# A change to a kernel

A Trainium2 kernel in raw Bass for eight cores. Each change is traced through the code before it is run; then its result is given, and at the end why.

## The reference

~~~python
import jax, jax.numpy as jnp
from jax import lax
import numpy as np
D_MODEL = 1024
BATCH = 4
SEQ = 4096
DEPTH = 2
PLE_DIM = 256
POOL_WINDOWS = (2, 4, 8, 16)
N_POOL_GROUPS = 4
POOL_WIDTH = D_MODEL
POOL_GROUP_DIM = POOL_WIDTH // N_POOL_GROUPS
SGU_WIDTH = D_MODEL
SGU_CHUNK = 128
SGU_GROUPS = 8
SGU_GROUP_DIM = SGU_WIDTH // SGU_GROUPS
N_BRANCH = 2
IN_WIDTH = POOL_WIDTH + 2 * SGU_WIDTH + N_BRANCH * D_MODEL
D_FF = 4 * D_MODEL
EPS = 1e-6
kernel_name = "hybrid_pool_sgu_gated_block"
def rmsnorm(x, g):
    xf = x.astype(jnp.float32)
    y = xf * lax.rsqrt(jnp.mean(xf * xf, axis=-1, keepdims=True) + EPS)
    return (y * g.astype(jnp.float32)).astype(x.dtype)
def layernorm(x, g, b):
    xf = x.astype(jnp.float32)
    mu = jnp.mean(xf, axis=-1, keepdims=True)
    xc = xf - mu
    y = xc * lax.rsqrt(jnp.mean(xc * xc, axis=-1, keepdims=True) + EPS)
    return (y * g.astype(jnp.float32) + b.astype(jnp.float32)).astype(x.dtype)
def pool_mixer(z, pool_w, pool_scale):
    B, S, _ = z.shape
    zf = z.astype(jnp.float32).reshape(B, S, N_POOL_GROUPS, POOL_GROUP_DIM)
    c = jnp.cumsum(zf, axis=1)
    t = jnp.arange(S)
    outs = []
    for gi, w in enumerate(POOL_WINDOWS):
        cg = c[:, :, gi]
        lagged = jnp.pad(cg, ((0, 0), (w, 0), (0, 0)))[:, :S]
        cnt = jnp.minimum(t + 1, w).astype(jnp.float32)[None, :, None]
        outs.append((cg - lagged) / cnt)
    pooled = (jnp.stack(outs, axis=2) - zf).astype(z.dtype)
    mixed = jnp.einsum('bsgc,gcd->bsgd', pooled, pool_w)
    return mixed.reshape(B, S, POOL_WIDTH) * pool_scale
def sgu_mixer(u, v, ln_g, ln_b, w_s, b_s):
    B, S, _ = v.shape
    n_chunks = S // SGU_CHUNK
    vn = layernorm(v, ln_g, ln_b).reshape(B, n_chunks, SGU_CHUNK, SGU_GROUPS, SGU_GROUP_DIM)
    causal = jnp.tril(jnp.ones((SGU_CHUNK, SGU_CHUNK), dtype=bool))
    ws = jnp.where(causal[None], w_s, jnp.zeros_like(w_s))
    mixed = jnp.einsum('hts,bcshd->bcthd', ws, vn) + b_s.T[None, None, :, :, None]
    return u * mixed.reshape(B, S, SGU_WIDTH)
def setup_inputs(seed: int = 0) -> dict:
    key = jax.random.key(seed)
    ks = jax.random.split(key, 24)
    def nrm(k, shape, scale):
        return jax.random.normal(k, shape, jnp.float32) * scale
    def gain(k, shape):
        return 1.0 + 0.05 * jax.random.normal(k, shape, jnp.float32)
    L, D = DEPTH, D_MODEL
    return {
        "x": nrm(ks[0], (BATCH, SEQ, D), 1.0),
        "p": nrm(ks[1], (DEPTH, BATCH, SEQ, PLE_DIM), 1.0),
        "pre_mix_g": gain(ks[2], (L, D)),
        "w_in": nrm(ks[3], (L, D, IN_WIDTH), D ** -0.5),
        "b_in": nrm(ks[4], (L, IN_WIDTH), 0.02),
        "pool_w": nrm(ks[5], (L, N_POOL_GROUPS, POOL_GROUP_DIM, POOL_GROUP_DIM), POOL_GROUP_DIM ** -0.5),
        "pool_scale": gain(ks[6], (L, POOL_WIDTH)),
        "sgu_ln_g": gain(ks[7], (L, SGU_WIDTH)),
        "sgu_ln_b": nrm(ks[8], (L, SGU_WIDTH), 0.02),
        "sgu_w_s": nrm(ks[9], (L, SGU_GROUPS, SGU_CHUNK, SGU_CHUNK), SGU_CHUNK ** -0.5),
        "sgu_b_s": 1.0 + 0.1 * jax.random.normal(ks[10], (L, SGU_GROUPS, SGU_CHUNK), jnp.float32),
        "w_pa": nrm(ks[11], (L, POOL_WIDTH, D), POOL_WIDTH ** -0.5),
        "w_pb": nrm(ks[12], (L, SGU_WIDTH, D), SGU_WIDTH ** -0.5),
        "w_o": nrm(ks[13], (L, D, D), D ** -0.5),
        "post_mix_g": gain(ks[14], (L, D)),
        "pre_ffn_g": gain(ks[15], (L, D)),
        "w_ff1": nrm(ks[16], (L, D, D_FF), D ** -0.5),
        "w_ff2": nrm(ks[17], (L, D_FF, D), D_FF ** -0.5),
        "post_ffn_g": gain(ks[18], (L, D)),
        "w_ple_gate": nrm(ks[19], (L, D, D), D ** -0.5),
        "w_ple_proj": nrm(ks[20], (L, PLE_DIM, D), PLE_DIM ** -0.5),
        "post_ple_g": gain(ks[21], (L, D)),
    }
def reference(x, p, pre_mix_g, w_in, b_in, pool_w, pool_scale, sgu_ln_g, sgu_ln_b, sgu_w_s,
              sgu_b_s, w_pa, w_pb, w_o, post_mix_g, pre_ffn_g, w_ff1, w_ff2, post_ffn_g,
              w_ple_gate, w_ple_proj, post_ple_g):
    B, S, D = x.shape
    for i in range(DEPTH):
        h = rmsnorm(x, pre_mix_g[i])
        proj = h @ w_in[i] + b_in[i]
        z = proj[..., :POOL_WIDTH]
        uv = jax.nn.gelu(proj[..., POOL_WIDTH:POOL_WIDTH + 2 * SGU_WIDTH])
        gates = jax.nn.sigmoid(proj[..., POOL_WIDTH + 2 * SGU_WIDTH:]).reshape(B, S, N_BRANCH, D)
        u, v = uv[..., :SGU_WIDTH], uv[..., SGU_WIDTH:]
        ya = pool_mixer(z, pool_w[i], pool_scale[i]) @ w_pa[i]
        yb = sgu_mixer(u, v, sgu_ln_g[i], sgu_ln_b[i], sgu_w_s[i], sgu_b_s[i]) @ w_pb[i]
        merged = gates[:, :, 0] * ya + gates[:, :, 1] * yb
        x = x + rmsnorm(merged @ w_o[i], post_mix_g[i])
        h = rmsnorm(x, pre_ffn_g[i])
        f = jnp.square(jax.nn.relu(h @ w_ff1[i])) @ w_ff2[i]
        x = x + rmsnorm(f, post_ffn_g[i])
        gate = jax.nn.sigmoid(x @ w_ple_gate[i])
        e = p[i] @ w_ple_proj[i]
        x = x + rmsnorm(gate * e, post_ple_g[i])
    return x
~~~

## The kernel

This version passes the check below. Parts that the changes do not touch are left out, as marked.

~~~python
import numpy as np
import concourse.bass as bass
import concourse.mybir as mybir
from contextlib import ExitStack
from concourse.bass_utils import run_bass_kernel_spmd
F32 = mybir.dt.float32
BF16 = mybir.dt.bfloat16
AF = mybir.ActivationFunctionType
ALU = mybir.AluOpType
D = 1024
L = 2
NCORES = 8
OWN = 2048
HALO = 128
NTOK = OWN + HALO
TT = 512
NTILE = 4
OWN0 = 32
COLS = OWN0 + TT
EPS = 1e-6
NBLK = 36
NCONST = L * 96 + 128 + 80
NWBUF = 4
BLK = 4096
SHORT_POOLW, SHORT_PROJ = 10, 34
V_PREMIX, V_POSTMIX, V_PREFFN, V_POSTFFN, V_POSTPLE, V_PSCALE, V_LNG, V_LNB = range(8)
POOL_WINDOWS = (2, 4, 8, 16)
SHORT_BLKS = (SHORT_POOLW, SHORT_PROJ)
SEM_NS = 90.0
TABLE_NS = 1300.0
HOLD_NS = 400.0
SWITCH_NS = 2500.0
ROUNDS = 8
NS_COL = 0.417
class Res:
    __slots__ = ("w", "rs", "const")
    def __init__(self, const=False):
        self.w = None
        self.rs = []
        self.const = const
class Op:
    __slots__ = ("i", "eng", "fns", "ns", "deps", "sem", "inc", "table", "nominal", "late", "tok", "users",
                 "left", "ready", "end", "due")
    def __init__(self, i, eng, fns, ns, deps, sem, inc, table, nominal, late):
        self.i, self.eng, self.fns, self.ns, self.deps = i, eng, fns, ns, deps
        self.sem, self.inc, self.table, self.nominal, self.late = sem, inc, table, nominal, late
        self.tok = None
        self.users = []
        self.left = 0
        self.ready = 0.0
        self.end = 0.0
        self.due = 0.0
class Prog:
    ENG = ("pe", "act", "dve", "pool", "sp")
    FREE = ("act", "dve")
    def __init__(self):
        self.ops = []
        self.semh = {}
        self.clock = 0.0
        self.spans = []
        self.q = {k: [] for k in self.ENG}
    def add_sem(self, key, handle):
        self.semh[key] = handle
    def _record(self, eng, fns, ns, reads, writes, sem, inc, table=None, late=0.0):
        deps = set()
        for r in reads:
# ... lines 67 to 83 left out
    def op(self, eng, ns, fn, reads=(), writes=(), table=None, late=0.0):
        return self._record(eng, [fn], ns, reads, writes, eng, 1, table, late)
    def group(self, fns, ns, reads=(), writes=()):
        return self._record("pe", fns, ns, reads, writes, "pe", 1)
    def dma(self, eng, sem, fn, ns, reads=(), writes=()):
        return self._record(eng, [fn], ns, reads, writes, sem, 16)
    def _links(self):
        for o in self.ops:
            o.users = []
        for o in self.ops:
            for d in o.deps:
                d.users.append(o)
# ... lines 96 to 187 left out
        def may(o):
            if o.table is None or o.table == table:
                return o.ready
            return max(o.ready, table_end + HOLD_NS)
# ... lines 192 to 248 left out
    def build(self, final_eng, final):
# ... lines 250 to 255 left out
        for k in self.ENG:
            seen = {}
            q = self.q[k]
            for o in order[k]:
                self._waits(k, o.deps, seen, q)
                q.extend(o.fns[:-1])
                s = self.semh[o.sem]
                q.append(lambda e, fn=o.fns[-1], s=s, n=o.inc: fn(e).then_inc(s, n))
            if k == final_eng:
                self._waits(k, final, seen, q)
    def _waits(self, k, deps, seen, q):
        need = {}
        for d in deps:
            key, val = d.tok
            if key == "pe" and k == "pe":
                continue
            if seen.get(key, 0) >= val:
                continue
            if need.get(key, 0) < val:
                need[key] = val
        for key, val in need.items():
            seen[key] = val
            s = self.semh[key]
            q.append(lambda e, s=s, val=val: e.wait_ge(s, val))
def R(n, const=False):
    return [Res(const) for _ in range(n)]
def act_ns(n, psum, ptrs=0):
    return (136.0 if psum else 190.0) + 0.833 * n + 93.0 * ptrs
def dve_ns(n, psum, rate=1.0):
    return (115.0 if psum else 185.0) + 1.042 * n / rate
def build_nc():
    nc = bass.Bass("TRN2", target_bir_lowering=False)
    xT = nc.dram_tensor("xT", [128, 8, NTOK], F32, kind="ExternalInput").ap()
    pT = nc.dram_tensor("pT", [L, 128, 2, NTOK], F32, kind="ExternalInput").ap()
    wst = nc.dram_tensor("wst", [L, NBLK, 128, BLK], F32, kind="ExternalInput").ap()
    cpack_d = nc.dram_tensor("cpack", [128, NCONST], F32, kind="ExternalInput").ap()
    bvrow_d = nc.dram_tensor("bvrow", [2, L * 1024], F32, kind="ExternalInput").ap()
    wsT_d = nc.dram_tensor("wsT", [128, L * 1024], F32, kind="ExternalInput").ap()
    bsbc_d = nc.dram_tensor("bsbc", [128, L * 1024], F32, kind="ExternalInput").ap()
    outT = nc.dram_tensor("outT", [128, 8, OWN], F32, kind="ExternalOutput").ap()
    P = Prog()
    with ExitStack() as es:
        def sb(name, shape, dt):
            return es.enter_context(nc.sbuf_tensor(name, shape, dt))
        WB = sb("WB", [128, NWBUF, BLK], BF16)
        BF = sb("BF", [128, 1024], F32)
        WSB = sb("WSB", [128, 1024], BF16)
        VB2 = sb("VB2", [2, L * 1024], BF16)
        CPACK = sb("CPACK", [128, NCONST], F32)
        CV = CPACK[:, 0:L * 64]
        BIN = CPACK[:, L * 64:L * 96]
        CM = CPACK[:, L * 96:L * 96 + 128]
        PC = CPACK[:, L * 96 + 128:NCONST]
        ONEB = sb("ONEB", [128, 128], BF16)
        ONEF = sb("ONEF", [128, 128], F32)
        EPSC = sb("EPSC", [128, 1], F32)
        EPSD = sb("EPSD", [128, 1], F32)
        TMP = sb("TMP", [128, 3, 528], F32)
        S1 = sb("S1", [128, COLS], F32)
        S2 = sb("S2", [128, COLS], F32)
        ZH = sb("ZH", [128, L, 8, 16], F32)
        T16 = sb("T16", [128, 16], F32)
        ST = sb("ST", [128, 2, 2, 6], F32)
        MVA = sb("MVA", [128, 2, 5, 2], F32)
        RSTD = sb("RSTD", [128, 2, 5], F32)
        NMR = sb("NMR", [128, 2, 5], F32)
        PS = es.enter_context(nc.psum_tensor("PS", [128, 8, 512], F32))
        for key in Prog.ENG + ("cst", "bv", "ws", "bs", "xh", "f0", "f1", "f2", "f3") + tuple("w%d" % i for i in range(NWBUF)):
            P.add_sem(key, es.enter_context(nc.semaphore("s_" + key)))
        rW, rPS, rTMP, rST = R(NWBUF), R(8), R(3), R(2)
        rBF, rWSB, rVB2, rS1, rS2, rT16 = (Res() for _ in range(6))
        rZH = [R(8) for _ in range(L)]
        rC, rOne = Res(), Res()
        rRSTD, rNMR = Res(), Res()
        class Stream:
            def __init__(self, s):
                self.s = s
                n = "AB"[s]
                self.xoff = 16 if s == 0 else 32
                self.X = sb("X" + n, [128, 8, COLS - self.xoff], F32)
                self.rX = R(8)
                self.off, self.U, self.rU, self.cb = [], [], [], []
                for i in range(7):
                    off = (0 if i in (0, 6) else 16) if s == 0 else 32
                    self.off.append(off)
                    self.rU.append(R(8))
                    self.cb.append((COLS - off) * 2)
                both = sb("U56" + n, [128, 8 * (2 * COLS - self.off[5] - self.off[6])], BF16)
                w5 = 8 * (COLS - self.off[5])
                for i in range(7):
                    if i == 5:
                        self.U.append(both[:, 0:w5])
                    elif i == 6:
                        self.U.append(both[:, w5:w5 + 8 * (COLS - self.off[6])])
                    else:
                        self.U.append(sb("U%d%s" % (i, n), [128, 8 * (COLS - self.off[i])], BF16)[:, :])
                self.RB = sb("RB" + n, [128, COLS - self.xoff], F32)
                self.rRB = Res()
# ... lines 354 to 358 left out
                for key in ("x", "o", "p", "e0", "e1"):
                    P.add_sem(key + n, es.enter_context(nc.semaphore("s_" + key + n)))
            def u(self, i, c, a, b):
                w = COLS - self.off[i]
                o = self.off[i]
                return self.U[i][:, c * w + a - o: c * w + b - o]
            def rr(self, i, b0, b1):
                cb = self.cb[i]
                return self.rU[i][b0 // cb: (b1 - 1) // cb + 1]
            def flat(self, i, b0, n, dt=F32):
                ap = self.U[i][:, b0 // 2: b0 // 2 + n * (2 if dt == F32 else 1)]
                return ap.bitcast(F32) if dt == F32 else ap
            def f(self, units, c, a, b, nch=1):
# ... lines 372 to 377 left out
                if nch == 1:
                    return ap[:, q, a - o: b - o], res
                return ap[:, q:q + nch, a - o: b - o], res
            def x(self, c, a, b):
                return self.X[:, c, a - self.xoff: b - self.xoff]
            def rb(self, a, b):
                return self.RB[:, a - self.xoff: b - self.xoff]
        SA, SB = Stream(0), Stream(1)
# ... lines 386 to 388 left out
        STREAMS = (SA, SB)
        psn = [0]
        def banks(n):
            b = psn[0]
            if b + n > 8:
                b = 0
            psn[0] = (b + n) % 8
            return list(range(b, b + n))
        tmn = [0]
        def tmp():
            t = tmn[0]
            tmn[0] = (t + 1) % 3
            return t
        def blocks(a, b):
            n = b - a
            if n <= 512:
                return [(a, n)]
            h = n // 2
            return [(a, h), (a + h, h)]
        def ps(bks, cbl):
            w = cbl[0][1]
            if len(bks) == 1:
                return PS[:, bks[0], 0:w]
            return PS[:, bks[0]:bks[0] + 2, 0:w]
        def sv(ap, cbl):
            return ap if len(cbl) == 1 else ap.rearrange("p (b w) -> p b w", b=2)
        stream = [(l, j) for _ in range(NTILE // 2) for l in range(L) for j in range(NBLK)]
        wstate = {"issued": 0, "cons": 0}
        def w_issue(behind=()):
            i = wstate["issued"]
            if i >= len(stream):
                return
            l, j = stream[i]
            b = i % NWBUF
            n = 2048 if j in SHORT_BLKS else BLK
            P.dma("pool", "w%d" % b,
                  lambda e: e.dma_start(out=WB[:, b, 0:n], in_=wst[l, j, :, 0:n]), 1.6 * n, reads=list(behind), writes=[rW[b]])
            wstate["issued"] += 1
        def w_take(n):
            i = wstate["cons"]
            wstate["cons"] += n
            return [(i + j) % NWBUF for j in range(n)]
        def cv(l, vi, c):
            col = (l * 8 + vi) * 8 + c
            return CV[:, col:col + 1]
        P.dma("sp", "cst", lambda e: e.dma_start(out=CPACK[:], in_=cpack_d), 700.0, writes=[rC])
        P.op("dve", 100.0, lambda e: e.memset(ONEB[:], 1.0), writes=[rOne])
        P.op("dve", 100.0, lambda e: e.memset(ONEF[:], 1.0), writes=[rOne])
        P.op("dve", 100.0, lambda e: e.memset(EPSC[:], EPS), writes=[rOne])
        P.op("act", 200.0, lambda e: e.activation(out=EPSD[:], in_=EPSC[:], func=AF.Ln), reads=[rOne], writes=[Res()], table="ln")
        rC.const = rOne.const = True
        XH = SA.flat(5, 0, 1024).rearrange("p (c t) -> p c t", c=8)
        rXH = SA.rr(5, 0, 4096)
        HH = SA.flat(2, 4224, 1024, BF16).rearrange("p (c t) -> p c t", c=8)
        rHH = SA.rr(2, 4224, 6272)
        SQH = SA.flat(3, 2112, 1024, BF16).rearrange("p (c t) -> p c t", c=8)
        rSQH = SA.rr(3, 2112, 4160)
        RBH = SA.flat(3, 4224, 128)
        rRBH = SA.rr(3, 4224, 4736)
        NTH = SA.flat(1, 4224, 1024, BF16)
        rNTH = SA.rr(1, 4224, 6272)
        VTH = SA.flat(4, 4224, 1024)
        rVTH = SA.rr(4, 4224, 8320)
        def load_x(S, t):
            a = OWN0 if t else 16
            c0 = HALO + t * TT - (OWN0 - a)
            n = COLS - a
            P.dma("sp", "xA" if S.s == 0 else "xB", lambda e: e.dma_start(
                out=S.X[:, :, a - S.xoff: COLS - S.xoff], in_=xT[:, :, c0:c0 + n]), 12000.0, writes=S.rX)
        def load_first():
            for d in range(4):
# ... lines 460 to 467 left out
        def load_x_early(S, t):
            c0 = HALO + t * TT
            for h in range(2):
                i = 5 + h
                o = S.off[i]
                ap = S.U[i][:, :].bitcast(F32).rearrange("p (c t) -> p c t", c=4)
                P.dma("sp", "e%d" % h + "AB"[S.s], lambda e, h=h, ap=ap, o=o: e.dma_start(
                    out=ap[:, :, OWN0 - o: COLS - o], in_=xT[:, 4 * h:4 * h + 4, c0:c0 + TT]), 6000.0, writes=S.rU[i])
# ... lines 476 to 514 left out
        def tail_ones(sq, rsq, cbl):
            bks = banks(len(cbl))
            for dc in range(8):
                fns = [lambda e, bk=bk, dc=dc, c0=c0, w=w: e.matmul(
                    PS[:, bk, 0:w], ONEB[:], sq(dc, c0, c0 + w), start=(dc == 0), stop=(dc == 7))
                    for bk, (c0, w) in zip(bks, cbl)]
                P.group(fns, sum(w for _, w in cbl) * NS_COL, reads=[rOne] + rsq(dc), writes=[rPS[bk] for bk in bks])
            return bks
        def rsqrt_of(dst, rdst, bks, cbl):
            n = sum(w for _, w in cbl)
            P.op("act", act_ns(n, True, 1), lambda e: e.activation(
                out=sv(dst, cbl), in_=ps(bks, cbl), func=AF.Ln, bias=EPSC[:, 0:1], scale=1.0 / D),
                reads=[rPS[bk] for bk in bks] + [rOne], writes=[rdst], table="ln")
            P.op("act", act_ns(n, False), lambda e: e.activation(out=dst, in_=dst, func=AF.Exp, scale=-0.5),
                 reads=[rdst], writes=[rdst], table="ln")
        class Pass:
            def __init__(self, S, st, l):
                self.S, self.l = S, l
                self.t = 2 * st + S.s
# ... lines 534 to 541 left out
            def sq(self, dc, a, b):
                return self.S.u(1, dc, a, b)
            def rsq(self, dc):
                return [self.S.rU[1][dc]]
            def xin(self, dc, a, b):
                if self.early:
                    return self.S.f((5, 6), dc, a, b)
                return self.S.x(dc, a, b), [self.S.rX[dc]]
            def premix_squares(self):
                a, b = (16, COLS) if self.halo else (OWN0, COLS)
                for dc in range(8):
                    xi, rx = self.xin(dc, a, b)
                    P.op("act", act_ns(b - a, False), lambda e, dc=dc, xi=xi: e.activation(
                        out=self.sq(dc, a, b), in_=xi, func=AF.Square), reads=rx, writes=self.rsq(dc))
# ... lines 556 to 566 left out
            def halo_norm(self):
# ... lines 568 to 581 left out
                P.op("dve", dve_ns(128, False), lambda e: e.tensor_copy(out=h3[:, :, 0:16], in_=HH[:, :, 96:112]),
                     reads=rHH, writes=S.rU[0])
            def fm(self, b, rhs, rrhs, nk, evac, cbl=None, fis=range(4), kstride=512, kouter=False, perk=False,
                   after=None):
                cbl = cbl or self.cbs
                n = sum(w for _, w in cbl)
                fis = list(fis)
                def mm(bk, k, fi, c0, w):
                    return lambda e: e.matmul(PS[:, bk, 0:w], WB[:, b, k * kstride + fi * 128: k * kstride + (fi + 1) * 128],
                                              rhs(k, c0, c0 + w), start=(k == 0), stop=(k == nk - 1))
                if kouter:
                    per = 4 // len(cbl)
                    for s0 in range(0, len(fis), per):
                        sub = fis[s0:s0 + per]
                        bkm = {fi: banks(len(cbl)) for fi in sub}
                        allb = [rPS[bk] for fi in sub for bk in bkm[fi]]
                        for k in range(nk):
                            fns = [mm(bkm[fi][ci], k, fi, c0, w) for fi in sub for ci, (c0, w) in enumerate(cbl)]
                            P.group(fns, n * len(sub) * NS_COL, reads=[rW[b]] + rrhs(k), writes=allb)
                            if k % 2 and k < nk - 1:
                                yield
                        for fi in sub:
                            evac(fi, bkm[fi])
                        yield
                    return
                for idx, fi in enumerate(fis):
                    bks = banks(len(cbl))
                    wr = [rPS[bk] for bk in bks]
                    step = 1 if (perk and idx == 0) else 8
                    for k0 in range(0, nk, step):
                        ks = range(k0, k0 + step)
                        fns = [mm(bks[ci], k, fi, c0, w) for k in ks for ci, (c0, w) in enumerate(cbl)]
                        P.group(fns, n * step * NS_COL, reads=[rW[b]] + [r for k in ks for r in rrhs(k)], writes=wr)
                        if k0 + step < nk and (k0 + step) % 8 == 0:
                            yield
                    evac(fi, bks)
                    if after is not None:
                        after(fi)
                    yield
            def h(self, k, a, b):
                return self.S.u(0, k, a, b)
            def rh(self, k):
                return [self.S.rU[0][k]]
            def z_half(self, b, half):
                S = self.S
                def evac(fi, bks):
                    slot = S.zn % S.zslots
                    S.zn += 1
                    w = COLS - S.zoff
                    b0 = slot * w * 4
                    self.pool_chunk(half * 4 + fi, S.flat(6, b0, w), S.rr(6, b0, b0 + w * 4), bks)
                yield from self.fm(b, self.h, self.rh, 8, evac, cbl=self.zcbs)
                w_done(S)
# ... lines 635 to 675 left out
            def vt(self, c):
                S = self.S
                i, b0 = (5, c * 4096) if c < 2 else (6, (c - 2) * 4096)
                return S.flat(i, b0, 1024), S.rr(i, b0, b0 + 4096)
            def chunks(self):
                return ([-1] if (self.halo and self.l == 0) else []) + [0, 1, 2, 3]
            def v_stage(self, bs):
                S, l = self.S, self.l
                for c in self.chunks():
# ... lines 685 to 714 left out
            def v_normed(self):
                S = self.S
                for c in self.chunks():
# ... lines 718 to 722 left out
                    P.op("act", act_ns(1024, False, 2), lambda e, c=c, src=src, dst=dst: e.activation(
                        out=dst, in_=src, func=AF.Identity, scale=S.RSTD[:, c + 1:c + 2], bias=S.NMR[:, c + 1:c + 2]),
                        reads=rs + [rRSTD, rNMR], writes=rd)
            def in_half(self, b, unit, func, table, bcol, half, after=None):
                S, l = self.S, self.l
                x0, x1 = self.r
                def evac(fi, bks):
                    fc = half * 4 + fi
                    col = l * 32 + bcol + fc
                    P.op("act", act_ns(self.n, True, 1), lambda e: e.activation(
                        out=sv(S.u(unit, fc, x0, x1), self.cbs), in_=ps(bks, self.cbs), func=func,
                        bias=BIN[:, col:col + 1]), reads=[rPS[bk] for bk in bks] + [rC], writes=[S.rU[unit][fc]],
                        table=table)
                yield from self.fm(b, self.h, self.rh, 8, evac, kouter=(unit == 3 and half == 0), after=after)
                w_done(S)
            def u_half(self, b, half):
                return self.in_half(b, 3, AF.Gelu_apprx_tanh, "gelu", 8, half)
            def ga_half(self, b, half):
                return self.in_half(b, 4, AF.Sigmoid, "sigmoid", 16, half)
            def gb_half(self, b, half):
                return self.in_half(b, 5, AF.Sigmoid, "sigmoid", 24, half,
                                    after=lambda fi: self.sgu_head(half * 4 + fi))
            def sgu_gate(self, h, src, rs, a, b):
                S, l = self.S, self.l
                tb = tmp()
                n = b - a
                bf = BF[:, h * 128:(h + 1) * 128]
                if n == 512:
                    out = TMP[:, tb, 0:n].rearrange("p (a t) -> p a t", a=4)
                    in0 = src.rearrange("p (a t) -> p a t", a=4)
                    in1 = bf.unsqueeze(1).broadcast_to([128, 4, 128])
                else:
                    out, in0, in1 = TMP[:, tb, 0:n], src, bf[:, 128 - n:128]
                P.op("dve", dve_ns(n, True), lambda e: e.scalar_tensor_tensor(
                    out=out, in0=in0, scalar=cv(l, V_LNG, h), in1=in1, op0=ALU.mult, op1=ALU.add),
                    reads=rs + [rC, rBF], writes=[rTMP[tb]])
                P.op("dve", dve_ns(n, False), lambda e: e.tensor_tensor(
                    out=S.u(3, h, a, b), in0=TMP[:, tb, 0:n], in1=S.u(3, h, a, b), op=ALU.mult),
                    reads=[rTMP[tb], S.rU[3][h]], writes=[S.rU[3][h]])
            def sgu_halo(self):
                bk = banks(1)[0]
                fns = [lambda e, h=h: e.matmul(
                    PS[:, bk, h * 16:(h + 1) * 16], NTH[:, h * 128:(h + 1) * 128],
                    WSB[:, h * 128 + 112:(h + 1) * 128], start=True, stop=True) for h in range(8)]
                P.group(fns, 600.0, reads=rNTH + [rWSB], writes=[rPS[bk]])
                for h in range(8):
                    self.sgu_gate(h, PS[:, bk, h * 16:(h + 1) * 16], [rPS[bk]], 16, 32)
            def sgu_head(self, h):
                S = self.S
                bk = banks(1)[0]
                fns = [lambda e, c=c: e.matmul(
                    PS[:, bk, c * 128:(c + 1) * 128], S.flat(2, c * 2048 + h * 256, 128, BF16),
                    WSB[:, h * 128:(h + 1) * 128], start=True, stop=True) for c in range(4)]
                P.group(fns, 512 * NS_COL, reads=S.rU[2] + [rWSB], writes=[rPS[bk]])
                self.sgu_gate(h, PS[:, bk, 0:512], [rPS[bk]], OWN0, COLS)
            def pm_stage(self, b4):
                S, l = self.S, self.l
                a, b = self.r
                for gi in range(8):
                    g, dh = gi // 2, gi % 2
                    bks = banks(len(self.cbs))
                    fns = []
                    for cc in range(2):
                        for bk, (c0, w) in zip(bks, self.cbs):
                            o0 = (g * 2 + cc) * 256 + dh * 128
                            fns.append(lambda e, bk=bk, o0=o0, g=g, cc=cc, c0=c0, w=w: e.matmul(
                                PS[:, bk, 0:w], WB[:, b4, o0:o0 + 128], S.u(1, 2 * g + cc, c0, c0 + w),
                                start=(cc == 0), stop=(cc == 1)))
                    P.group(fns, 2 * self.n * NS_COL, reads=[rW[b4], S.rU[1][2 * g], S.rU[1][2 * g + 1]],
                            writes=[rPS[bk] for bk in bks])
                    rp = [rPS[bk] for bk in bks]
                    out = sv(S.u(0, gi, a, b), self.cbs)
                    if gi % 2 == 0:
                        P.op("dve", dve_ns(self.n, True), lambda e, bks=bks, gi=gi, out=out: e.tensor_scalar(
                            out=out, in0=ps(bks, self.cbs), scalar1=cv(l, V_PSCALE, gi), scalar2=None, op0=ALU.mult),
                            reads=rp + [rC], writes=[S.rU[0][gi]])
                    else:
                        P.op("act", act_ns(self.n, True, 1), lambda e, bks=bks, gi=gi, out=out: e.activation(
                            out=out, in_=ps(bks, self.cbs), func=AF.Identity, scale=cv(l, V_PSCALE, gi)),
                            reads=rp + [rC], writes=[S.rU[0][gi]])
                    if gi % 4 == 3:
                        yield
                w_done(S)
            def pa_half(self, blk, half):
                S = self.S
                a, b = self.r
                def evac(fi, bks):
                    oc = half * 4 + fi
                    ga = sv(S.u(4, oc, a, b), self.cbs)
                    P.op("dve", dve_ns(self.n, True), lambda e: e.tensor_tensor(
                        out=ga, in0=ps(bks, self.cbs), in1=ga, op=ALU.mult),
                        reads=[rPS[bk] for bk in bks] + [S.rU[4][oc]], writes=[S.rU[4][oc]])
                yield from self.fm(blk, self.h, self.rh, 8, evac, perk=(half == 0))
                w_done(S)
            def pb_half(self, blk, half):
                S = self.S
                a, b = self.r
                def evac(fi, bks):
                    oc = half * 4 + fi
                    gb = S.u(5, oc, a, b)
                    P.op("dve", dve_ns(self.n, True), lambda e: e.tensor_tensor(
                        out=sv(gb, self.cbs), in0=ps(bks, self.cbs), in1=sv(gb, self.cbs), op=ALU.mult),
                        reads=[rPS[bk] for bk in bks] + [S.rU[5][oc]], writes=[S.rU[5][oc]])
                    P.op("dve", dve_ns(self.n, False, 2), lambda e: e.tensor_tensor(
                        out=gb, in0=gb, in1=S.u(4, oc, a, b), op=ALU.add),
                        reads=[S.rU[5][oc], S.rU[4][oc]], writes=[S.rU[5][oc]])
                yield from self.fm(blk, lambda k, c0, c1: S.u(3, k, c0, c1), lambda k: [S.rU[3][k]], 8, evac,
                                   perk=(half == 0))
                w_done(S)
            def evac_O(self, units, oc, bks, vi):
                S, l = self.S, self.l
                a, b = self.r
                rp = [rPS[bk] for bk in bks]
                o, ro = S.f(units, oc, a, b)
                P.op("act", act_ns(self.n, True), lambda e: e.activation(
                    out=sv(self.sq(oc, a, b), self.cbs), in_=ps(bks, self.cbs), func=AF.Square),
                    reads=rp, writes=self.rsq(oc) + rp)
                if oc % 2:
                    P.op("act", act_ns(self.n, True, 1), lambda e: e.activation(
                        out=sv(o, self.cbs), in_=ps(bks, self.cbs), func=AF.Identity, scale=cv(l, vi, oc)),
                        reads=rp + [rC], writes=ro)
                else:
                    P.op("dve", dve_ns(self.n, True), lambda e: e.tensor_scalar(
                        out=sv(o, self.cbs), in0=ps(bks, self.cbs), scalar1=cv(l, vi, oc), scalar2=None, op0=ALU.mult),
                        reads=rp + [rC], writes=ro)
            def o_half(self, blk, half):
                S = self.S
                yield from self.fm(blk, lambda k, c0, c1: S.u(5, k, c0, c1), lambda k: [S.rU[5][k]], 8,
                                   lambda fi, bks: self.evac_O((2, 3), half * 4 + fi, bks, V_POSTMIX),
                                   kouter=(half == 0))
                w_done(S)
            def norm(self):
                S = self.S
                a, b = self.r
                bks = tail_ones(self.sq, self.rsq, self.cbs)
                rsqrt_of(S.rb(a, b), S.rRB, bks, self.cbs)
# ... lines 859 to 886 left out
            def post_mix(self):
                self.norm()
                self.residual((2, 3), hunit=0, hvi=V_PREFFN)
            def acts(self, k):
                return 2 + k // 8, k % 8
            def ff1_block(self, blk, j):
                S = self.S
                a, b = self.r
                def evac(fi, bks):
                    u, c = self.acts(j * 4 + fi)
                    tb = tmp()
                    t = TMP[:, tb, 0:self.n]
                    rp = [rPS[bk] for bk in bks]
                    P.op("act", act_ns(self.n, True), lambda e: e.activation(
                        out=sv(t, self.cbs), in_=ps(bks, self.cbs), func=AF.Relu), reads=rp, writes=[rTMP[tb]])
                    P.op("dve", dve_ns(self.n, True), lambda e: e.tensor_tensor(
                        out=sv(S.u(u, c, a, b), self.cbs), in0=ps(bks, self.cbs), in1=sv(t, self.cbs), op=ALU.mult),
                        reads=rp + [rTMP[tb]], writes=[S.rU[u][c]])
                yield from self.fm(blk, self.h, self.rh, 8, evac, kouter=(j == 0))
                w_done(S)
            def ffn_eps(self):
                S = self.S
                a, b = self.r
                for dc in range(8):
                    P.op("act", act_ns(self.n, False), lambda e, dc=dc: e.activation(
                        out=self.sq(dc, a, b), in_=S.x(dc, a, b), func=AF.Square), reads=[S.rX[dc]], writes=self.rsq(dc))
            def ffn_eps2(self):
                S = self.S
# ... lines 915 to 923 left out
            def ff2_block(self, blk, j):
                S = self.S
                def rhs(k, c0, c1):
                    u, c = self.acts(k)
                    return S.u(u, c, c0, c1)
                def rrhs(k):
                    u, c = self.acts(k)
                    return [S.rU[u][c]]
                yield from self.fm(blk, rhs, rrhs, 32, lambda fi, bks: self.evac_O((6, 0), j, bks, V_POSTFFN),
                                   fis=[0], kstride=128)
                w_done(S)
            def post_ffn(self):
                S = self.S
# ... lines 937 to 946 left out
            def load_p(self):
                S = self.S
                a, b = self.r
                c0 = HALO + self.t * TT - (OWN0 - a)
                P.dma("pool", "pA" if S.s == 0 else "pB", lambda e: e.dma_start(
                    out=S.PB[:, :, 0:self.n], in_=pT[self.l, :, :, c0:c0 + self.n]), 1500.0, writes=[S.rPB])
            def ple_stage(self, bs):
                S = self.S
                a, b = self.r
                bp = bs[1]
                for half in range(2):
                    gate = {}
                    def evac(fi, bks, half=half, gate=gate):
                        tb = tmp()
                        gate[fi] = tb
                        t = TMP[:, tb, 0:self.n]
                        P.op("act", act_ns(self.n, True), lambda e: e.activation(
                            out=sv(t, self.cbs), in_=ps(bks, self.cbs), func=AF.Sigmoid),
                            reads=[rPS[bk] for bk in bks], writes=[rTMP[tb]], table="sigmoid")
# ... lines 966 to 989 left out
            def ple_first(self, blk, evac, after):
                S = self.S
                pend = []
                def ev(fi, bks):
                    pend.append((fi, bks))
                for _ in self.fm(blk, lambda k, c0, c1: S.u(2, k, c0, c1), lambda k: [S.rU[2][k]], 8, ev, kouter=True):
                    while pend:
                        fi, bks = pend.pop(0)
                        evac(fi, bks)
                        after(fi)
                    yield
            def post_ple(self):
                self.norm()
                self.residual((3, 4), vi=V_POSTPLE)
                if self.last:
                    S = self.S
                    t = self.t
                    for dc in range(8):
                        stores.append(P.dma("sp", "oA" if S.s == 0 else "oB", lambda e, dc=dc: e.dma_start(
                            out=outT[:, dc, t * TT:(t + 1) * TT], in_=S.x(dc, OWN0, COLS)), 1500.0, reads=[S.rX[dc]]))
        stores = []
        def w_done(S, n=1):
            if S.s == 1:
                for _ in range(n):
                    w_issue()
        def run(gens, inserts=()):
            ins = sorted(inserts, key=lambda x: x[0])
            i = 0
            for gen in gens:
                for _ in gen:
                    while ins and ins[0][0] <= i:
                        ins.pop(0)[1]()
                    i += 1
            for _, fn in ins:
                fn()
        def v_norm():
            P.op("act", 300.0, lambda e: e.activation(
                out=RSTD[:], in_=MVA[:, :, :, 1], func=AF.Ln, bias=EPSC[:, 0:1], scale=1.0),
                reads=SA.rMV + SB.rMV + [rOne], writes=[rRSTD], table="ln")
            P.op("act", 210.0, lambda e: e.activation(out=RSTD[:], in_=RSTD[:], func=AF.Exp, scale=-0.5),
                 reads=[rRSTD], writes=[rRSTD], table="ln")
            P.op("dve", 100.0, lambda e: e.scalar_tensor_tensor(
                out=NMR[:], in0=MVA[:, :, :, 0], scalar=-1.0, in1=RSTD[:], op0=ALU.mult, op1=ALU.mult),
                reads=SA.rMV + SB.rMV + [rRSTD], writes=[rNMR])
        P.op("dve", 60.0, lambda e: e.memset(MVA[:], 1.0), writes=SA.rMV + SB.rMV)
        load_first()
        first = Pass(SA, 0, 0)
        first.premix_squares()
        first.premix_norm()
        first.halo_norm()
        bias_setup()
        sgu_setup(0, SA, 2, 0)
        prev = None
        for st in range(NTILE // 2):
            for l in range(L):
                A, B = Pass(SA, st, l), Pass(SB, st, l)
                nxt = (st, 1) if l == 0 else ((st + 1, 0) if st + 1 < NTILE // 2 else None)
                def both(n, gens, ia=(), ib=()):
                    bs = w_take(n)
                    run(gens(A, bs), ia)
                    run(gens(B, bs), ib)
                ia = []
                if prev is not None:
                    ia.append((0, prev.post_ple))
                ia += [(4 if prev is None else 0, B.premix_squares), (6 if prev is None else 9, B.premix_norm),
                       (10, lambda: sgu_setup2(l))]
                both(3, lambda T, w: [T.u_half(w[0], 0), T.u_half(w[1], 1), T.z_half(w[2], 0)], ia)
                if prev is not None and prev.last:
                    load_x(SB, B.t)
                bs = w_take(3)
                run([A.v_stage(bs), A.ga_half(bs[2], 0)])
                run([B.v_stage(bs)])
                v_norm()
                A.v_normed()
                B.v_normed()
                run([B.ga_half(bs[2], 0)])
                if st == 0 and l == 0:
                    A.sgu_halo()
                both(3, lambda T, w: [T.z_half(w[0], 1), T.ga_half(w[1], 1), T.gb_half(w[2], 0)])
                both(3, lambda T, w: [T.gb_half(w[0], 1), T.pm_stage(w[1]), T.pa_half(w[2], 0)])
                both(2, lambda T, w: [T.pa_half(w[0], 1), T.pb_half(w[1], 0)])
                both(3, lambda T, w: [T.pb_half(w[0], 1), T.o_half(w[1], 0), T.o_half(w[2], 1)],
                     (), [(0, A.post_mix)])
                both(3, lambda T, w: [T.ff1_block(w[j], j) for j in range(3)],
                     [(0, B.post_mix), (4, A.ffn_eps), (11, A.ffn_eps2)], [(4, B.ffn_eps)])
                A.load_p()
                B.load_p()
                both(3, lambda T, w: [T.ff1_block(w[j], 3 + j) for j in range(3)], [(1, B.ffn_eps2)])
                both(2, lambda T, w: [T.ff1_block(w[j], 6 + j) for j in range(2)])
                both(2, lambda T, w: [T.ff2_block(w[j], j) for j in range(2)])
                both(3, lambda T, w: [T.ff2_block(w[j], 2 + j) for j in range(3)])
                both(3, lambda T, w: [T.ff2_block(w[j], 5 + j) for j in range(3)], (), [(0, A.post_ffn)])
                bs = w_take(3)
                if nxt is not None and A.last:
                    load_x_early(SA, 2 * nxt[0])
                run([A.ple_stage(bs)], [(0, B.post_ffn)])
                if nxt is not None:
                    sgu_setup(nxt[1], SA, 2, 0)
                if nxt is not None and B.last:
                    load_x_early(SB, 2 * nxt[0] + 1)
                ins = [(0, A.post_ple)]
                if nxt is not None:
                    NA = Pass(SA, *nxt)
                    ins += [(0, NA.premix_squares), (7, NA.premix_norm)]
                run([B.ple_stage(bs)], ins)
                if nxt is not None and A.last:
                    load_x(SA, 2 * nxt[0])
                prev = B
        prev.post_ple()
        P.build("sp", stores)
        with nc.Block() as block:
            @block.tensor
            def _(e):
                for f in P.q["pe"]:
                    f(e)
            @block.scalar
            def _(e):
                for f in P.q["act"]:
                    f(e)
            @block.vector
            def _(e):
                for f in P.q["dve"]:
                    f(e)
            @block.gpsimd
            def _(e):
                for f in P.q["pool"]:
                    f(e)
            @block.sync
            def _(e):
                for f in P.q["sp"]:
                    f(e)
    return nc
def _fm8(v):
    return np.ascontiguousarray(v.reshape(8, 128).T)
def _blk_k512(W, col0):
    K = W.shape[0]
    return W[:, col0:col0 + 512].reshape(K // 128, 128, 512).transpose(1, 0, 2).reshape(128, -1)
def _build_wstream(inp):
    ws = np.zeros((L, NBLK, 128, BLK), np.float32)
    for l in range(L):
        w_in = inp["w_in"][l]
        order = [1024, 1536, 0, 2048, 2560, 3072, 512, 3584, 4096, 4608]
        for j, c0 in enumerate(order):
            ws[l, j] = _blk_k512(w_in, c0)
        ws[l, SHORT_POOLW, :, :2048] = inp["pool_w"][l].reshape(4, 2, 128, 256).transpose(2, 0, 1, 3).reshape(128, 2048)
        for i, name in enumerate(("w_pa", "w_pb", "w_o")):
            for half in range(2):
                ws[l, 11 + 2 * i + half] = _blk_k512(inp[name][l], half * 512)
        for j in range(8):
            ws[l, 17 + j] = _blk_k512(inp["w_ff1"][l], j * 512)
        w2 = inp["w_ff2"][l]
        for j in range(8):
            ws[l, 25 + j] = w2[:, j * 128:(j + 1) * 128].reshape(32, 128, 128).transpose(1, 0, 2).reshape(128, BLK)
        for half in range(2):
            ws[l, 33 + 2 * half] = _blk_k512(inp["w_ple_gate"][l], half * 512)
        ws[l, SHORT_PROJ, :, :2048] = inp["w_ple_proj"][l].reshape(2, 128, 1024).transpose(1, 0, 2).reshape(128, 2048)
    return ws
_NC_CACHE = {}
def make_in_maps(inp):
    x, p = inp["x"], inp["p"]
    B, S, _ = x.shape
    wst = _build_wstream(inp)
    cvec = np.zeros((128, L * 64), np.float32)
    names = ["pre_mix_g", "post_mix_g", "pre_ffn_g", "post_ffn_g", "post_ple_g", "pool_scale", "sgu_ln_g", "sgu_ln_b"]
    for l in range(L):
        for vi, nm in enumerate(names):
            cvec[:, (l * 8 + vi) * 8:(l * 8 + vi + 1) * 8] = _fm8(inp[nm][l])
    binfm = np.zeros((128, L * 32), np.float32)
    bvrow = np.zeros((2, L * 1024), np.float32)
    for l in range(L):
        b = inp["b_in"][l]
        for gi, c0 in enumerate((0, 1024, 3072, 4096)):
            binfm[:, l * 32 + gi * 8: l * 32 + (gi + 1) * 8] = _fm8(b[c0:c0 + 1024])
        bvrow[:, l * 1024:(l + 1) * 1024] = b[2048:3072]
    wsT = np.ascontiguousarray(inp["sgu_w_s"].transpose(3, 0, 1, 2)).reshape(128, L * 1024)
    bsbc = np.ascontiguousarray(np.broadcast_to(inp["sgu_b_s"].reshape(1, L * 1024), (128, L * 1024)))
    si = np.arange(128)
    cmask = (si[:, None] <= si[None, :]).astype(np.float32)
    in_maps = []
    for c in range(NCORES):
        b, half = c // 2, c % 2
# ... lines 1171 to 1190 left out
def kernel(**inputs):
    inp = {k: np.asarray(v, dtype=np.float32) for k, v in inputs.items()}
    B, S, _ = inp["x"].shape
# ... lines 1194 to 1200 left out
        b, half = c // 2, c % 2
# ... lines 1202 to 1205 left out
~~~

## The check

Each version is built for the chip and then run in the instruction-level simulator with its race detector on. The run must end, and the outputs must be finite and agree with the reference within bounds. A version can fail by a data race, a semaphore race, a deadlock, NaN or inf, wrong values, a read of memory that it has not written, or a refusal by the build. The simulator fills memory that was never written with NaN and refuses most reads of bytes that still belong to an earlier tile.

## Change 1, to the kernel above

~~~diff
--- before.py
+++ after.py
@@ -293,6 +293,7 @@
     wsT_d = nc.dram_tensor("wsT", [128, L * 1024], F32, kind="ExternalInput").ap()
     bsbc_d = nc.dram_tensor("bsbc", [128, L * 1024], F32, kind="ExternalInput").ap()
     outT = nc.dram_tensor("outT", [128, 8, OWN], F32, kind="ExternalOutput").ap()
+    wfold = nc.dram_tensor("wfold", [L, 2, 128, BLK], BF16, kind="Internal").ap()
     P = Prog()
     with ExitStack() as es:
         def sb(name, shape, dt):
@@ -320,7 +321,7 @@
         RSTD = sb("RSTD", [128, 2, 5], F32)
         NMR = sb("NMR", [128, 2, 5], F32)
         PS = es.enter_context(nc.psum_tensor("PS", [128, 8, 512], F32))
-        for key in Prog.ENG + ("cst", "bv", "ws", "bs", "xh", "f0", "f1", "f2", "f3") + tuple("w%d" % i for i in range(NWBUF)):
+        for key in Prog.ENG + ("cst", "fo00", "fo01", "fo10", "fo11", "bv", "ws", "bs", "xh", "f0", "f1", "f2", "f3") + tuple("w%d" % i for i in range(NWBUF)):
             P.add_sem(key, es.enter_context(nc.semaphore("s_" + key)))
         rW, rPS, rTMP, rST = R(NWBUF), R(8), R(3), R(2)
         rBF, rWSB, rVB2, rS1, rS2, rT16 = (Res() for _ in range(6))
@@ -412,15 +413,24 @@
             return PS[:, bks[0]:bks[0] + 2, 0:w]
         def sv(ap, cbl):
             return ap if len(cbl) == 1 else ap.rearrange("p (b w) -> p b w", b=2)
-        stream = [(l, j) for _ in range(NTILE // 2) for l in range(L) for j in range(NBLK)]
+        stream = [(st, l, j) for st in range(NTILE // 2) for l in range(L) for j in range(NBLK)
+                  if st == 0 or j != SHORT_POOLW]
+        rFD = [R(2) for _ in range(L)]
+        rFB = [R(4), R(4)]
         wstate = {"issued": 0, "cons": 0}
         def w_issue(behind=()):
             i = wstate["issued"]
             if i >= len(stream):
                 return
-            l, j = stream[i]
+            st, l, j = stream[i]
             b = i % NWBUF
             n = 2048 if j in SHORT_BLKS else BLK
+            if st > 0 and j in (SHORT_POOLW + 1, SHORT_POOLW + 2):
+                h = j - SHORT_POOLW - 1
+                P.dma("pool", "w%d" % b, lambda e: e.dma_start(out=WB[:, b, :], in_=wfold[l, h]), 0.9 * n,
+                      reads=list(behind) + [rFD[l][h]], writes=[rW[b]])
+                wstate["issued"] += 1
+                return
             P.dma("pool", "w%d" % b,
                   lambda e: e.dma_start(out=WB[:, b, 0:n], in_=wst[l, j, :, 0:n]), 1.6 * n, reads=list(behind), writes=[rW[b]])
             wstate["issued"] += 1
@@ -775,34 +785,6 @@
                     WSB[:, h * 128:(h + 1) * 128], start=True, stop=True) for c in range(4)]
                 P.group(fns, 512 * NS_COL, reads=S.rU[2] + [rWSB], writes=[rPS[bk]])
                 self.sgu_gate(h, PS[:, bk, 0:512], [rPS[bk]], OWN0, COLS)
-            def pm_stage(self, b4):
-                S, l = self.S, self.l
-                a, b = self.r
-                for gi in range(8):
-                    g, dh = gi // 2, gi % 2
-                    bks = banks(len(self.cbs))
-                    fns = []
-                    for cc in range(2):
-                        for bk, (c0, w) in zip(bks, self.cbs):
-                            o0 = (g * 2 + cc) * 256 + dh * 128
-                            fns.append(lambda e, bk=bk, o0=o0, g=g, cc=cc, c0=c0, w=w: e.matmul(
-                                PS[:, bk, 0:w], WB[:, b4, o0:o0 + 128], S.u(1, 2 * g + cc, c0, c0 + w),
-                                start=(cc == 0), stop=(cc == 1)))
-                    P.group(fns, 2 * self.n * NS_COL, reads=[rW[b4], S.rU[1][2 * g], S.rU[1][2 * g + 1]],
-                            writes=[rPS[bk] for bk in bks])
-                    rp = [rPS[bk] for bk in bks]
-                    out = sv(S.u(0, gi, a, b), self.cbs)
-                    if gi % 2 == 0:
-                        P.op("dve", dve_ns(self.n, True), lambda e, bks=bks, gi=gi, out=out: e.tensor_scalar(
-                            out=out, in0=ps(bks, self.cbs), scalar1=cv(l, V_PSCALE, gi), scalar2=None, op0=ALU.mult),
-                            reads=rp + [rC], writes=[S.rU[0][gi]])
-                    else:
-                        P.op("act", act_ns(self.n, True, 1), lambda e, bks=bks, gi=gi, out=out: e.activation(
-                            out=out, in_=ps(bks, self.cbs), func=AF.Identity, scale=cv(l, V_PSCALE, gi)),
-                            reads=rp + [rC], writes=[S.rU[0][gi]])
-                    if gi % 4 == 3:
-                        yield
-                w_done(S)
             def pa_half(self, blk, half):
                 S = self.S
                 a, b = self.r
@@ -812,7 +794,8 @@
                     P.op("dve", dve_ns(self.n, True), lambda e: e.tensor_tensor(
                         out=ga, in0=ps(bks, self.cbs), in1=ga, op=ALU.mult),
                         reads=[rPS[bk] for bk in bks] + [S.rU[4][oc]], writes=[S.rU[4][oc]])
-                yield from self.fm(blk, self.h, self.rh, 8, evac, perk=(half == 0))
+                yield from self.fm(blk, lambda k, c0, c1: S.u(1, k, c0, c1),
+                                   lambda k: [S.rU[1][k], rFB[half][k // 2]], 8, evac, perk=(half == 0))
                 w_done(S)
             def pb_half(self, blk, half):
                 S = self.S
@@ -1022,6 +1005,33 @@
                     i += 1
             for _, fn in ins:
                 fn()
+        def fold(l, bp, bs):
+            for i in range(8):
+                w = WB[:, bp, i * 256:(i + 1) * 256]
+                P.op("dve", dve_ns(256, False, 2), lambda e, w=w, i=i: e.tensor_scalar(
+                    out=w, in0=w, scalar1=cv(l, V_PSCALE, i), scalar2=None, op0=ALU.mult),
+                    reads=[rW[bp], rC], writes=[rW[bp]])
+            for half in range(2):
+                b = bs[half]
+                for g in range(4):
+                    bk = banks(2) if psn[0] < 7 else banks(2)
+                    for cc in range(2):
+                        fns = [lambda e, dc=dc, cc=cc, g=g, b=b, bk=bk: e.matmul(
+                            PS[:, bk[cc], :], WB[:, bp, (g * 2 + dc) * 256 + cc * 128:(g * 2 + dc) * 256 + cc * 128 + 128],
+                            WB[:, b, (g * 2 + dc) * 512:(g * 2 + dc + 1) * 512], start=(dc == 0), stop=(dc == 1))
+                            for dc in range(2)]
+                        P.group(fns, 2 * 512 * NS_COL, reads=[rW[bp], rW[b], rFB[half][g]], writes=[rPS[bk[cc]]])
+                    for cc in range(2):
+                        k = g * 2 + cc
+                        out = WB[:, b, k * 512:(k + 1) * 512]
+                        if cc:
+                            P.op("act", act_ns(512, True), lambda e, out=out, bk=bk: e.activation(
+                                out=out, in_=PS[:, bk[1], :], func=AF.Copy), reads=[rPS[bk[1]]], writes=[rFB[half][g]])
+                        else:
+                            P.op("dve", dve_ns(512, True), lambda e, out=out, bk=bk: e.tensor_copy(
+                                out=out, in_=PS[:, bk[0], :]), reads=[rPS[bk[0]]], writes=[rFB[half][g]])
+                P.dma("sp", "fo%d%d" % (l, half), lambda e, half=half, b=b: e.dma_start(out=wfold[l, half], in_=WB[:, b, :]), 4000.0,
+                      reads=rFB[half] + [rW[b]], writes=[rFD[l][half]])
         def v_norm():
             P.op("act", 300.0, lambda e: e.activation(
                 out=RSTD[:], in_=MVA[:, :, :, 1], func=AF.Ln, bias=EPSC[:, 0:1], scale=1.0),
@@ -1066,8 +1076,21 @@
                 if st == 0 and l == 0:
                     A.sgu_halo()
                 both(3, lambda T, w: [T.z_half(w[0], 1), T.ga_half(w[1], 1), T.gb_half(w[2], 0)])
-                both(3, lambda T, w: [T.gb_half(w[0], 1), T.pm_stage(w[1]), T.pa_half(w[2], 0)])
-                both(2, lambda T, w: [T.pa_half(w[0], 1), T.pb_half(w[1], 0)])
+                if st == 0:
+                    bs = w_take(4)
+                    run([A.gb_half(bs[0], 1)])
+                    fold(l, bs[1], bs[2:])
+                    run([B.gb_half(bs[0], 1)])
+                    w_done(B.S)
+                    bs = bs[2:]
+                else:
+                    bs = w_take(1)
+                    run([A.gb_half(bs[0], 1)])
+                    run([B.gb_half(bs[0], 1)])
+                    bs = w_take(2)
+                run([A.pa_half(bs[0], 0), A.pa_half(bs[1], 1)])
+                run([B.pa_half(bs[0], 0), B.pa_half(bs[1], 1)])
+                both(1, lambda T, w: [T.pb_half(w[0], 0)])
                 both(3, lambda T, w: [T.pb_half(w[0], 1), T.o_half(w[1], 0), T.o_half(w[2], 1)],
                      (), [(0, A.post_mix)])
                 both(3, lambda T, w: [T.ff1_block(w[j], j) for j in range(3)],
@@ -1131,7 +1154,7 @@
         order = [1024, 1536, 0, 2048, 2560, 3072, 512, 3584, 4096, 4608]
         for j, c0 in enumerate(order):
             ws[l, j] = _blk_k512(w_in, c0)
-        ws[l, SHORT_POOLW, :, :2048] = inp["pool_w"][l].reshape(4, 2, 128, 256).transpose(2, 0, 1, 3).reshape(128, 2048)
+        ws[l, SHORT_POOLW, :, :2048] = inp["pool_w"][l].transpose(0, 2, 1).reshape(4, 2, 128, 256).transpose(2, 0, 1, 3).reshape(128, 2048)
         for i, name in enumerate(("w_pa", "w_pb", "w_o")):
             for half in range(2):
                 ws[l, 11 + 2 * i + half] = _blk_k512(inp[name][l], half * 512)
~~~

### Trace

1. The diff, hunk by hunk.
- `wfold`: a new Internal DRAM tensor [2, 2, 128, 4096] in BF16.
- Four semaphores `fo00` to `fo11`, each registered in `P`.
- `stream` entries become `(st, l, j)`, and block 10 is left out when `st` is 1. New resources `rFD[l][h]` and `rFB[half][g]` appear. `w_issue` loads blocks 11 and 12 from `wfold` when `st > 0`.
- `pm_stage` is removed. It read U1, wrote U0 and called `w_done`.
- `pa_half` takes its moving operand from U1 and adds `rFB` to its reads.
- `fold` scales the pool block in place, multiplies it into both `w_pa` slots, overwrites them and stores them to DRAM.
- The main loop takes 4 blocks, or 1 and then 2, and then runs pa, pa and pb.
- The host packs `pool_w` transposed.

2. Algebra of the fold. The old path was sum over c of pooled[c] * pool_w[g,c,d], times scale[d], then times w_pa[d,o]. The new weight must be W[c,o] = sum over d of pool_w[g,c,d] * scale[d] * w_pa[d,o]. The host makes [g,d,c], reshapes to [g, dc, p, c] and transposes to [p, g, dc, c], so column (g*2+dc)*256+c on partition p holds pool_w[g, c, dc*128+p]. The scale loop multiplies columns i*256 to i*256+255 by `cv(l, V_PSCALE, i)`, which is channel i*128+p with i = g*2+dc. That is the right scale for d.

3. Matmul indices. The stationary slice at `(g * 2 + dc) * 256 + cc * 128` is [d on partitions, c]. The moving slice `(g*2+dc)*512` wide 512 is w_pa rows (g*2+dc)*128+p. For g=0, cc=1: columns 128..255 and 384..511 against columns 0..511 and 512..1023. For g=3, dc=1, cc=1: columns 1920..2047 against 3584..4095. The output is [c, o] with 512 fp32 columns, exactly one 2 KiB bank. `start` is set on dc=0 and `stop` on dc=1, with one group per bank. Output k = g*2+cc goes to k*512, the layout that `fm` reads with `kstride=512`. Both operands are BF16.

4. Does an in-place evacuation destroy rows that a matmul still needs? Group g reads only rows 2g and 2g+1 of slot b, and both cc groups are recorded before either evacuation. Each reads `rFB[half][g]`, and the evacuation writes it. The DVE copy therefore has both PE groups as earlier readers. The ACT copy also follows the cc=1 group through `rPS[bk[1]]` and the DVE copy through `rFB`. Other groups' rows are disjoint. The body of `_record` is partly left out; its calls here take the same reads-and-writes form used throughout.

5. Banks. `banks(2)` on both branches gives a pair that never passes 8: from psn 7 it wraps to 0. One bank is read only by DVE and the other only by ACT, so no two engines read the same bank. The PE write that later reuses a bank follows its evacuation through `rPS`. The Trainium skill's PSUM page says that two engines must stay apart per bank and quadrant, and these pairs satisfy it.

6. Slot accounting in the first pass. On the premise that four blocks are issued ahead (`load_first` is partly left out), done = 9 before `w_take(4)` and blocks 9, 10, 11, 12 sit in slots 1, 2, 3, 0. `fold` uses slots 2, 3, 0, all with recorded loads. B's `gb_half` ends with `w_done` and issues block 13 into slot 1. The extra `w_done(B.S)` issues block 14 into slot 2, after every fold read of the pool block has been recorded. The two B `pa_half` calls issue 15 and 16 into slots 3 and 0. `both(1)` takes 13. The removed `w_done` of `pm_stage` is replaced one for one.

7. Slot accounting later. For st=0 the blocks up to `o_half` are 9+4+1+3 = 17. For st=1 they are 9+1+2+1+3 = 16, one less, which matches a list of 35 per layer. The whole list has 72+70 = 142 entries. Issue and take both use the running index modulo 4, so the shorter list does not shift one against the other. The consumer of each index still meets the right block: after block 9 in st=1 come 11, 12 and then 13.

8. Can the evacuation writes collide with a slot reload, as they declare only `rFB` and not `rW[b]`? The next load of slot b writes `rW[b]` and waits for its readers: the pa groups of A and B and the store DMA. The pa groups read `rFB[half][k // 2]` for every k, so they follow the ACT copies, which follow the DVE copies. The reload is therefore ordered behind all eight evacuations. The matmuls read `rW[b]`, which puts the original load before the evacuations.

9. In st=0, do the pa halves see finished weights? k=0 reads `rFB[half][0]` and k=7 reads `rFB[half][3]`. The last writer of each is the ACT copy. PE skips waits only on its own semaphore, and here the token is `act`. Stationary reads come after the wait.

10. DRAM round trip. The store reads all four `rFB[half]` and `rW[b]`, and covers all 4096 columns, since 8 chunks of 512 were written. It runs on sp from BF16 to BF16, so no cast is asked of a hardware queue, which the Trainium skill's DMA page reserves for GpSimd. Each `fo` semaphore is used once, reaching 16. The reload reads `rFD[l][h]`, so the pool queue waits for 16, the full completion count. h = j-10-1 gives 0 for block 11 and 1 for block 12. Nothing reads `wfold` before st=1, and both layers are stored in st=0.

11. Second fold at l=1. `rFB` is shared across layers, so the evacuations also wait for layer 0's pa readers and store. All of those are recorded earlier, so no dependency points forward. Sp and pool likewise wait only on earlier records, and no cycle arises.

12. U1 as pa's operand. The removed stage read `S.u(1, 2g+cc, c0, c0+w)` over the same `self.cbs`, including 16..543 in two blocks of 264 for the halo pass. `pool_chunk` is partly left out, but the range asked of it is unchanged. The next printed writer of U1 is `evac_O`, which writes `rsq`, i.e. `rU[1]`, and so follows the pa readers. U0 loses a writer; the printed readers of U0 after this point belong to the FFN, following the residual that is called with `hunit=0`.

13. Operand legality and closures. The DVE scale is an exact in-place BF16 SBUF operation with an fp32 pointer scalar, and its 8 steps are chained by `rW[bp]`. `AF.Copy` reads PSUM and writes BF16 SBUF; the skill lists copy among the fillers present in every table set. Lambdas bind `i`, `w`, `g`, `dc`, `cc`, `bk`, `out`, `half` and `b`; `l` and `bp` are parameters. `w_issue` has fresh locals on each call. SBUF does not grow.

14. Precision. Pool weights are rounded to BF16 after scaling, and the product once more to BF16, while the old BF16 rounding of the mixed activations disappears. The error stays of the same size.

15. Weighing. The riskiest access is the in-place overwrite of `WB[:, b, k*512:(k+1)*512]` without `rW[b]`. It is closed by the matmul's `reads=[rW[bp], rW[b], rFB[half][g]]` and by pa's `rFB[half][k // 2]`. No printed line leaves a fault, so a pass is forecast; what remains open is in the omitted scheduler and in `load_first`.

Verdict before the run: it passes the check (chance of passing: 90 in 100).

### Result

The version passed the check. It also gave the right result on a Trainium2 chip.

## Why change 1 passed

A near version gave wrong values:

~~~text
output 0 (4, 4096, 1024): relative error 1.055e-01 (under 2e-2 is asked for); farthest at (0, 2809, 1020): -2.6221771240234375 for -6.049809455871582
~~~

From that version to this one:

~~~diff
--- before.py
+++ after.py
@@ -1081,6 +1081,6 @@
                     run([A.gb_half(bs[0], 1)])
                     fold(l, bs[1], bs[2:])
+                    run([B.gb_half(bs[0], 1)])
                     w_done(B.S)
-                    run([B.gb_half(bs[0], 1)])
                     bs = bs[2:]
                 else:
~~~

Slots are recycled purely by recording order: `w_issue` takes `b = i % NWBUF` and does not know which block a stream has yet to use. The narrow place is the added `w_done(B.S)`, which frees the pool block's slot. In the passing version `run([B.gb_half(bs[0], 1)])` is recorded first. Its matmuls read block 9 in slot 1, its own `w_done` then loads block 13 there, and the extra call loads block 14 into slot 2, whose readers in `fold` are already recorded.

The near version calls `w_done(B.S)` first, so block 13 (first `w_pb` half) is recorded into slot 1 before B's reads of block 9. The recorded dependency then makes those matmuls wait for the wrong weights. That gives finite values and no race.

The message fits. Only stream B is hit, only with `st == 0`, and only in channels 512 to 1023 of that gate; later steps spread the error. Position 2809 is 761 past 2048, likely the second half's tile 1 (512 to 1023), which is stream B at `st` 0. The rule comes from the code, and the near run supports it. The in-place fold is held by `reads=[rW[bp], rW[b], rFB[half][g]]` and by `rFB[half][k // 2]` in `pa_half`.

The trace in hindsight. The forecast was right. Step 6 decided it: it recorded B's `gb_half` before the extra `w_done(B.S)` and placed blocks 13 and 14 in slots 1 and 2, which recounts correctly. It did not ask what the opposite order would do, and step 15 ranked the in-place overwrite as riskiest instead; the near run shows that this order is at least as fragile. Step 6 rested on `load_first` issuing four blocks ahead, step 4 on `_record`, step 12 on `pool_chunk` and `residual`, and step 15 left the scheduler open. The pass, in the simulator and on the chip, settles these for this version, as well as the rounding in step 14.

To carry over. When a change adds or moves a slot-release call in a ring indexed modulo its size, compute which slot that call refills and check that every reader of the old block, in both streams, is recorded before it.
